# A change to a kernel

A Trainium2 kernel in raw Bass. Each change is traced through the code before it is run; then its result is given, and at the end why.

## The inputs

From the reference program:

~~~python
D_MODEL = 1024
BATCH = 1
SEQ = 1024
DEPTH = 2
N_EVEN = (DEPTH + 1) // 2
N_ODD = DEPTH // 2
POOL_WIDTH = D_MODEL // 2
POOL_WINDOWS = (2, 4, 8, 16)
POOL_GROUPS = len(POOL_WINDOWS)
POOL_GROUP_DIM = POOL_WIDTH // POOL_GROUPS
DIFF_WIDTH = D_MODEL // 2
DIFF_HEAD_DIM = 64
DIFF_HEADS = DIFF_WIDTH // (2 * DIFF_HEAD_DIM)
EVEN_INNER = POOL_WIDTH + DIFF_WIDTH
EVEN_IN_COLS = POOL_WIDTH + 3 * DIFF_WIDTH + EVEN_INNER
EVEN_SPLITS = (POOL_WIDTH, POOL_WIDTH + DIFF_WIDTH, POOL_WIDTH + 2 * DIFF_WIDTH, POOL_WIDTH + 3 * DIFF_WIDTH)
ATTN_BLOCK = 128
RET_HEADS = 8
RET_KEY_DIM = D_MODEL // RET_HEADS
RET_VAL_DIM = D_MODEL // RET_HEADS
RET_QK = RET_HEADS * RET_KEY_DIM
RET_INNER = RET_HEADS * RET_VAL_DIM
RET_IN_COLS = 2 * RET_QK + 2 * RET_INNER
RET_SPLITS = (RET_QK, 2 * RET_QK, 2 * RET_QK + RET_INNER)
RET_CHUNK = 128
EPS = 1e-6
kernel_name = "hybrid_pool_diffattn_retention_gated"
_drawn_inputs = setup_inputs
def setup_inputs(seed: int = 0) -> dict:
    key = jax.random.key(seed)
    ks = jax.random.split(key, 24)
    f32 = jnp.float32
    nrm = lambda k, shape, scale: jax.random.normal(k, shape, f32) * scale
    E, O = N_EVEN, N_ODD
    return {
        "x": jax.random.normal(ks[0], (BATCH, SEQ, D_MODEL), f32),
        "even_ln": 1.0 + nrm(ks[1], (E, D_MODEL), 0.05),
        "even_w_in": nrm(ks[2], (E, D_MODEL, EVEN_IN_COLS), D_MODEL ** -0.5),
        "even_pool_w": nrm(ks[3], (E, POOL_GROUPS, POOL_GROUP_DIM, POOL_GROUP_DIM), POOL_GROUP_DIM ** -0.5),
        "even_pool_scale": 1.0 + nrm(ks[4], (E, POOL_WIDTH), 0.1),
        "even_q_gain": 1.0 + nrm(ks[5], (E, DIFF_HEAD_DIM), 0.05),
        "even_k_gain": 1.0 + nrm(ks[6], (E, DIFF_HEAD_DIM), 0.05),
        "even_lam_q1": nrm(ks[7], (E, DIFF_HEAD_DIM), 0.1),
        "even_lam_k1": nrm(ks[8], (E, DIFF_HEAD_DIM), 0.1),
        "even_lam_q2": nrm(ks[9], (E, DIFF_HEAD_DIM), 0.1),
        "even_lam_k2": nrm(ks[10], (E, DIFF_HEAD_DIM), 0.1),
        "even_head_gain": 1.0 + nrm(ks[11], (E, 2 * DIFF_HEAD_DIM), 0.05),
        "even_w_out": nrm(ks[12], (E, EVEN_INNER, D_MODEL), EVEN_INNER ** -0.5),
        "odd_ln": 1.0 + nrm(ks[13], (O, D_MODEL), 0.05),
        "odd_w_in": nrm(ks[14], (O, D_MODEL, RET_IN_COLS), D_MODEL ** -0.5),
        "odd_norm_g": 1.0 + nrm(ks[15], (O, RET_INNER), 0.05),
        "odd_norm_b": nrm(ks[16], (O, RET_INNER), 0.02),
        "odd_w_out": nrm(ks[17], (O, RET_INNER, D_MODEL), RET_INNER ** -0.5),
    }
def setup_inputs(seed=0):
    import zlib
    import numpy as np
    out = dict(_drawn_inputs(seed))
    spreads = {}
    factors = {'even_q_gain': 3.042,
     'even_k_gain': 2.947,
     'even_lam_k1': 33.104,
     'even_lam_q2': 8.0,
     'even_lam_k2': 31.451,
     'even_head_gain': 2.743,
     'odd_norm_b': 6.076,
     'even_lam_q1': 8.0,
     'odd_norm_g': 2.935}
    for name, (base, spread) in spreads.items():
        noise = np.random.default_rng([zlib.crc32(name.encode()), seed]).standard_normal(out[name].shape)
        drawn = base * np.exp(spread * noise) if base else spread * noise
        out[name] = __import__('jax').numpy.asarray(drawn.astype(out[name].dtype))
    for name, factor in factors.items():
        out[name] = (out[name] * factor).astype(out[name].dtype)
    return out
~~~

## The kernel

This version passes the check below. Parts that the changes do not touch are left out, as marked.

~~~python
import concourse.bass as bass
from concourse import mybir
from contextlib import ExitStack
from functools import partial
import math
D = 1024
SEQ = 1024
P = 128
KT = D // P
NB = SEQ // P
HALF = 512
AH = 4
PG = 4
RH = 8
EPS = 1e-6
LAM_INIT = 0.8 - 0.6 * math.exp(0.0)
NEG = -1e30
OUT0 = 4 * AH + 2 * PG
IN1 = OUT0 + D // P
OUT1 = IN1 + 4 * RH
TILES = OUT1 + D // P
PHASE_TILE = (0, OUT0, IN1, OUT1)
K_ORDER = ([*range(KT)], [4, 5, 6, 7, 3, 2, 1, 0], [*range(KT)], [*range(KT)])
COLS = dict(g0=(0, 8), g1=(8, 8), pool_scale=(16, 4), q_gain=(20, 1), k_gain=(21, 1), head_gain=(22, 1),
            norm_g=(23, 8), norm_b=(31, 8), lam=(39, 256))
N_COLS = 295
CONST = dict(ident=(0, 128), causal=(128, 128), zeta=(256, 8), xi=(264, 8), decay=(272, 8),
             undecay=(280, 8), maps=(288, 2), ones=(290, 1), inv_count=(291, 64))
N_CONST = 355
WARM_UP = 4
Z_LAG = 3
def retention_tile(h, b):
    if h < Z_LAG:
        return 2 * IN1 + 6 * h + b - 2 if b >= 2 else None
    if h < RH:
        return 2 * IN1 + 6 * Z_LAG + 8 * (h - Z_LAG) + b
    return 2 * IN1 + 6 * Z_LAG + 8 * (RH - Z_LAG) + b if b < 2 * Z_LAG else None
def score_parts(b):
    keys = P * (b + 1)
    return [(c, min(HALF, keys - c)) for c in range(0, keys, HALF)]
def turn_parts(b):
    return [(k, min(4, b + 1 - k)) for k in range(0, b + 1, 4)]
def block_before(a, b, lag):
    n = NB * a + b - lag
    return (n // NB, n % NB) if 0 <= n < AH * NB else None
def numbered(keys):
    keys = list(keys)
    assert len(set(keys)) == len(keys)
    return {k: i + 1 for i, k in enumerate(keys)}
SCORES = numbered(("score", a, b, m, i) for a in range(AH) for b in range(NB) for m in range(2)
                  for i in range(len(score_parts(b))))
BLOCKS = numbered((a, b) for a in range(AH) for b in range(NB))
def turn_steps():
    for h in range(AH + 1):
        for b in range(NB):
            if block_before(h - 1, b, 1):
                a1, b1 = block_before(h - 1, b, 1)
                for i in range(len(turn_parts(b1))):
                    yield ("probs", a1, b1, i)
            if h == 0 and b == 3:
                yield ("stat", 0)
            if h == 0 and b == 4:
                yield from [("rms", 0, 0), ("rms", 0, 1)]
            if h >= 1 and b == 1:
                yield from [("v", h - 1, 0), ("v", h - 1, 1)]
            if b == 2 and h >= 2:
                yield from [("headout", h - 2, 0), ("headout", h - 2, 1)]
            if h < AH:
                if b == (4 if h else 5):
                    yield ("qstat", h)
                if b == 5:
                    yield ("kstat", h)
                if b == 6:
                    yield from [("qnorm", h, 0), ("qnorm", h, 1)]
                if b == 7:
                    yield from [("knorm", h, 0), ("knorm", h, 1)]
            if h == AH and b >= 3 and b % 2:
                yield from [("pool", (b - 3) // 2, 0), ("pool", (b - 3) // 2, 1)]
    for i in range(len(turn_parts(NB - 1))):
        yield ("probs", AH - 1, NB - 1, i)
    yield from [("pool", PG - 1, 0), ("pool", PG - 1, 1)]
    yield from [("headout", AH - 1, 0), ("headout", AH - 1, 1)]
    for h in range(RH + 1):
        for b in range(NB):
            if h == 0 and b == 4:
                yield ("stat", 1)
            if h == 0 and b == 5:
                yield from [("rms", 1, 0), ("rms", 1, 1)]
            if h >= 1 and b == 5:
                yield from [("ry", h - 1, 0), ("ry", h - 1, 1)]
            if b == 6 and h < RH:
                yield from [("rk", h, 0), ("rk", h, 1)]
            if b == 7 and h < RH:
                yield from [("rv", h, 0), ("rv", h, 1)]
TURN = numbered(turn_steps())
POWERS = numbered(
# ... lines 97 to 100 left out
WIDE = numbered([("zeros",), ("stat", 0)] + [(c, h) for h in range(AH) for c in "qk"] + [("stat", 1)])
GATES = numbered([("head", a) for a in range(AH)] + [("pool", i, f) for i in range(PG) for f in range(2)]
                 + [("ret", a) for a in range(RH - 1)] + [("ret", RH - 1, 0), ("ret", RH - 1, 1)])
RET_STEPS = ("scores0", "scores1", "add0", "add1", "out0", "out1")
def ret_step(a, name):
    return len(RET_STEPS) * a + RET_STEPS.index(name) + 1
def build_trunk(nc, xT, w_stream, cols_in, const_in, dist_in, pool_w_in, x1T, outT):
    fp32, f32r = mybir.dt.float32, mybir.dt.float32r
    ACT, ALU, AX = mybir.ActivationFunctionType, mybir.AluOpType, mybir.AxisListType
    with ExitStack() as ctx:
        def sb(name, shape, dt=fp32):
            return ctx.enter_context(nc.sbuf_tensor(name, shape, dt))
        def sem(name):
            return ctx.enter_context(nc.semaphore(name))
        x_hi = sb("x_hi", [P, KT, SEQ], f32r)
        x_lo = sb("x_lo", [P, KT, SEQ], f32r)
        state = sb("state", [P, KT, SEQ])
# ... lines 118 to 125 left out
        rms_sq = sb("rms_sq", [P, NB])
        squares = sb("squares", [P, SEQ])
        wide = sb("wide", [P, NB, P])
        qT = sb("qT", [P, 2, SEQ])
        kT = sb("kT", [P, 2, SEQ])
        vT = sb("vT", [P, SEQ])
        v = sb("v", [P, NB, P])
        alibi = sb("alibi", [P, SEQ])
# ... lines 134 to 158 left out
        def col(name, i=0, n=1):
            at, _ = COLS[name]
            return cols[:, at + i:at + i + n]
        def con(name, i=0, n=1):
            at, _ = CONST[name]
            return const[:, at + i:at + i + n]
        ident, causal = con("ident", 0, P), con("causal", 0, P)
        def chunks(ap):
            return ap.rearrange("p (n d) -> p n d", n=NB)
        r_qT, r_kT, r_v = qT[:, 0, :], kT[:, 0, :], v
        k_hat, r_state = chunks(probs[:, 0, 0, :]), chunks(probs[:, 0, 1, :])
        masked, y = chunks(probs[:, 1, 0, :]), chunks(probs[:, 1, 1, :])
        z_now = head_norm[:, :, :].rearrange("p n d -> p (n d)")
        z_last = head_out[:, :, :].rearrange("p n d -> p (n d)")
        residual = probs[:, 1].rearrange("p m (i s) -> p (m i) s", s=HALF)
        square_ring = probs[:, 0].rearrange("p m (i s) -> p (m i) s", s=HALF)
        u_raw, window_sum = (qT[:, 0, :], vT), (kT[:, 0, :], squares)
        pooled = head_norm[:, :, :].rearrange("p n d -> p (n d)")
        pool_gate = (qT[:, 0, :], vT)
        bank = [ctx.enter_context(nc.psum_tensor(f"bank{i}", [P, HALF], fp32)) for i in range(8)]
        ps_proj, ps_turn, ps_score, ps_out = bank[0:2], bank[2:4], bank[4:7], bank[7]
        ps_ret = dict(scores0=bank[4], scores1=bank[5], add0=bank[6], add1=bank[7], out0=bank[4], out1=bank[5])
# ... lines 181 to 202 left out
        s_first = sem("s_first")
# ... lines 204 to 206 left out
        s_exps = sem("s_exps")
        s_link = sem("s_link")
        s_sqh = sem("s_sqh")
        s_score = sem("s_score")
        s_biased = sem("s_biased")
        s_max = sem("s_max")
        s_exp = sem("s_exp")
# ... lines 214 to 217 left out
        s_pool = sem("s_pool")
# ... lines 219 to 223 left out
        def z_buffer(h, b):
            return z_last if b in (2, 3) else z_now
        def placed(t, f):
            return s_placed[f], t + 1
        def turned(key):
            n = TURN[key] - 1
            return s_turned[n % 2], n // 2 + 1
        def ready(phase, k, f):
            if phase == 0:
                return s_x[k][f], 16
            if phase == 1:
                return turned(("headout", k - PG, f)) if k >= PG else (s_mix0, 2 * (PG - 1 - k) + f + 1)
            if phase == 2:
                return placed(OUT0 + k, f)
            return s_mix, 2 * k + f + 1
        def half(f):
            return slice(f * HALF, (f + 1) * HALF)
        def tok(n):
            return slice(n * P, (n + 1) * P)
        block = ctx.enter_context(nc.Block())
        @block.sync
        def _(sp):
# ... lines 246 to 248 left out
            def load_weights(t):
                if t >= 2:
                    sp.wait_ge(s_wlo, t - 1)
                sp.dma_start(w_raw[:, t % 2], w_stream[t]).then_inc(s_raw[t % 2], 16)
# ... lines 253 to 258 left out
            for t in range(2, TILES + 4):
                if t < TILES:
                    load_weights(t)
                for layer, first, source in ((0, OUT0, xT_v), (1, OUT1, x1_v)):
# ... lines 263 to 274 left out
                    if 0 <= e < KT:
                        for f in range(2):
                            sp.wait_ge(*placed(first + e, f))
                            if layer:
                                sp.dma_start(out_v[:, e, half(f)], state[:, e, half(f)]).then_inc(s_out, 16)
                            else:
                                sp.dma_start(x1_v[:, e, half(f)], state[:, e, half(f)]).then_inc(s_x1, 16)
            sp.wait_ge(s_out, 16 * 2 * KT)
        @block.gpsimd
        def _(pool):
            nc.gpsimd.memset(minus_half[:], -0.5).then_inc(s_half, 1)
            pool.wait_ge(s_half, 1)
            def argument(key):
                if key[0] in ("head", "group"):
                    return s_powin, key[1] + 1 + (AH if key[0] == "group" else 0)
                return turned(key if key[0] == "stat" else (key[0] + "stat", key[1]))
            levels = [0]
            def windows(i):
                pool.wait_ge(*placed(OUT0 - 2 * PG + i, 1))
                if i:
                    pool.wait_ge(s_pool, i)
                for j in range(PG - i):
                    total, into, shift = window_sum[(j - 1) % 2] if j else u_raw[i % 2], window_sum[j % 2], 1 << j
                    nc.gpsimd.tensor_copy(into[:, 0:shift], total[:, 0:shift])
                    nc.gpsimd.tensor_tensor(into[:, shift:], total[:, shift:], total[:, 0:SEQ - shift],
                                            ALU.add).then_inc(s_level, 1)
                    levels[0] += 1
                    pool.wait_ge(s_level, levels[0])
            for key, i in POWERS.items():
                n = 16 if key[0] in ("q", "k") else NB
                pool.wait_ge(*argument(key))
                nc.gpsimd.tensor_tensor(pow_out[:, i % 2, 0:n], pow_in[:, 0:n], minus_half[:, 0:n],
                                        ALU.pow).then_inc(s_pow, 1)
# ... lines 308 to 311 left out
        def _(pe):
            def project(n, *steps):
                t, f = n // 2, n % 2
                if f == 0:
# ... lines 316 to 332 left out
            def turn_bank(key):
                n = TURN[key] - 1
                if n >= 2:
                    pe.wait_ge(s_turned[n % 2], n // 2)
                return ps_turn[n % 2]
            def turn4(key, source, *after):
                if after:
                    pe.wait_ge(*after)
                into = turn_bank(key)
                for i in range(4):
                    last = nc.tensor.transpose(into[:, tok(i)], source(i), ident)
                last.then_inc(s_turn, 1)
            def both_halves(name, *rest, source, after):
                return [partial(turn4, (name, *rest, f), lambda i, f=f: source(4 * f + i), *after) for f in range(2)]
            def turn_wide(name, *rest, column):
                return both_halves(name, *rest, source=lambda i: wide[:, i, :], after=(s_wide, WIDE[column]))
            def token_stats(layer):
                pe.wait_ge(s_acc, 2 * KT * (layer + 1))
                into = turn_bank(("stat", layer))
                for n in range(NB):
                    last = nc.tensor.matmul(into[:, n:n + 1], squares[:, tok(n)], con("ones"), start=True, stop=True)
                last.then_inc(s_turn, 1)
            def head_stats(name, h, squared):
                pe.wait_ge(s_sqh, squared)
                into = turn_bank((name, h))
                for n in range(NB):
                    last = nc.tensor.matmul(into[:, 2 * n:2 * n + 2], squares[:, tok(n)], con("maps", 0, 2),
                                            start=True, stop=True)
                last.then_inc(s_turn, 1)
            def scores(a, b):
                if b == 0:
                    pe.wait_ge(*turned(("knorm", a, 1)))
                for m in range(2):
                    rows = slice(64 * m, 64 * m + 64)
                    for i, (c, n) in enumerate(score_parts(b)):
                        step = SCORES["score", a, b, m, i]
                        if step > 3:
                            pe.wait_ge(s_biased, step - 3)
                        nc.tensor.matmul(ps_score[(step - 1) % 3][:, 0:n], qT[rows, a % 2, tok(b)],
                                         kT[rows, a % 2, c:c + n], start=True, stop=True).then_inc(s_score, 1)
            def turn_probs_part(a, b, i, k0, n):
                pe.wait_ge(s_comb, BLOCKS[a, b])
                into = turn_bank(("probs", a, b, i))
                for j in range(n):
                    last = nc.tensor.transpose(into[:, tok(j)], probs[:, b % 2, 0, tok(k0 + j)], ident)
                last.then_inc(s_turn, 1)
            def turn_probs(a, b):
                return [partial(turn_probs_part, a, b, i, k0, n) for i, (k0, n) in enumerate(turn_parts(b))]
            def values(a, b):
                if b == 0:
                    pe.wait_ge(*turned(("v", a, 0)))
                    pe.wait_ge(*turned(("v", a, 1)))
                pe.wait_ge(*turned(("probs", a, b, len(turn_parts(b)) - 1)))
                if BLOCKS[a, b] > 1:
                    pe.wait_ge(s_kept, BLOCKS[a, b] - 1)
                for k in range(b + 1):
                    last = nc.tensor.matmul(ps_out[:, 0:P], probsT[:, k, :], v[:, k, :],
                                            start=(k == 0), stop=(k == b))
                last.then_inc(s_av, 1)
            def turn_head_output(a):
                return both_halves("headout", a, source=lambda i: head_norm[:, i, :], after=(s_hnorm, a + 1))
            def pool_product(i, f):
                pe.wait_ge(s_pool, i + 1)
                nc.tensor.matmul(turn_bank(("pool", i, f))[:], pool_w[:, PG - 1 - i, :],
                                 pooled[:, half(f)], start=True, stop=True).then_inc(s_turn, 1)
            pe.wait_ge(s_wide, 1)
            for _ in range(WARM_UP):
                nc.tensor.matmul(ps_score[0][:], wide[:, 0, :], wide[:, 0:4, :], start=True, stop=True)
            for h in range(AH + 1):
                for b in range(NB):
                    if h == 0 and b == 2:
                        pe.wait_ge(s_small, 48)
                    if h >= 1 and b:
                        scores(h - 1, b)
                    if block_before(h - 1, b, 2):
                        values(*block_before(h - 1, b, 2))
                    steps = []
                    if h >= 1 and not b:
                        steps += [partial(scores, h - 1, b)]
                    if block_before(h - 1, b, 1):
                        steps += turn_probs(*block_before(h - 1, b, 1))
                    if h == 0 and b == 3:
                        steps += [partial(token_stats, 0)]
                    if h == 0 and b == 4:
                        steps += turn_wide("rms", 0, column=("stat", 0))
                    if h >= 1 and b == 1:
                        steps += both_halves("v", h - 1, source=lambda i: vT[:, tok(i)],
                                             after=placed(4 * h - 2, 1) if h >= 2 else (s_first, 3))
                    if h >= 2 and b == 2:
                        steps += turn_head_output(h - 2)
                    if h < AH and b == (4 if h else 5):
# ... lines 424 to 446 left out
            def outputs(a):
                for g in range(2):
                    pe.wait_ge(s_mask, 2 * a + g + 1)
                    pe.wait_ge(s_state, 2 * a + g + 1)
                    for n in range(4 * g, 4 * g + 4):
                        into = ps_ret[f"out{g}"][:, tok(n % 4)]
                        last = nc.tensor.matmul(into, masked[:, n, :], r_v[:, n, :], start=True, stop=(n == 0))
                        if n:
                            last = nc.tensor.matmul(into, r_qT[:, tok(n)], r_state[:, n - 1, :],
                                                    start=False, stop=True)
                    last.then_inc(s_ret, 1)
# ... lines 458 to 503 left out
        def _(act):
# ... lines 505 to 507 left out
            def weights_hi(t):
                if t < TILES:
                    act.wait_ge(s_raw[t % 2], 16 * (t // 2 + 1))
                    if t >= 2:
                        act.wait_ge(s_proj, 2 * (t - 1))
                    nc.scalar.copy(w_hi[:, t % 2], w_raw[:, t % 2]).then_inc(s_whi, 1)
            def split_hi(phase, f, tiles=range(KT)):
                if phase:
                    act.wait_ge(s_proj, 2 * PHASE_TILE[phase] - 1 + f)
                for i in tiles:
                    k = K_ORDER[phase][i]
                    act.wait_ge(*ready(phase, k, f))
                    if phase in (0, 2):
                        nc.scalar.activation(x_hi[:, k, half(f)], state[:, k, half(f)], ACT.Identity,
                                             scale=col("g0" if phase == 0 else "g1", k)).then_inc(s_xhi, 1)
                    else:
                        nc.scalar.copy(x_hi[:, k, half(f)], state[:, k, half(f)]).then_inc(s_xhi, 1)
            def token_square(n, layer, k, f):
                act.wait_ge(*ready(2 * layer, k, f))
                if n >= 4:
                    act.wait_ge(s_acc, n - 3)
                if n == 2 * KT:
                    act.wait_ge(s_turn, TURN["probs", AH - 1, NB - 2, 1])
                nc.scalar.activation(square_ring[:, n % 4, :], state[:, k, half(f)], ACT.Square).then_inc(s_sq, 1)
            def from_turn(key, n):
                act.wait_ge(s_turn, TURN[key])
                return ps_turn[(TURN[key] - 1) % 2][:, 0:n]
            def copy_turned(key, out):
                nc.scalar.copy(out, from_turn(key, out.free_size())).then_inc(turned(key)[0], 1)
            def scale_pooled(i):
                g = PG - 1 - i
                for f in range(2):
                    key = ("pool", i, f)
                    nc.scalar.activation(state[:, g, half(f)], from_turn(key, HALF), ACT.Identity,
                                         scale=col("pool_scale", g)).then_inc(turned(key)[0], 1)
            def copy_probs(a, b):
                if BLOCKS[a, b] > 1:
                    act.wait_ge(s_av, BLOCKS[a, b] - 1)
                for i, (k0, n) in enumerate(turn_parts(b)):
                    copy_turned(("probs", a, b, i), probsT[:, k0:k0 + n, :])
            def keep_values(a, b):
                act.wait_ge(s_av, BLOCKS[a, b])
                if b == 0:
                    if a >= 1:
                        act.wait_ge(s_hnorm, a)
                act.wait_ge(s_kept, BLOCKS[a, b] - 1) if BLOCKS[a, b] > 1 else None
                nc.scalar.activation(junk_act[:], ps_out[:, 0:P], ACT.Square, accum_out=head_sq[:, a % 2, b:b + 1])
                nc.scalar.copy(head_out[:, b, :], ps_out[:, 0:P]).then_inc(s_kept, 1)
            act.wait_ge(s_half, 1)
            nc.scalar.activation(junk_act[:, 0:16], minus_half[:], ACT.Identity)
# ... lines 558 to 561 left out
            for h in range(AH + 1):
                a = h - 1
                for b in range(NB):
                    if h >= 1 and b == 0:
                        act.wait_ge(*placed(4 * a + 3, 1))
                        nc.scalar.activation(state[:, PG + a, :], state[:, PG + a, :], ACT.Silu).then_inc(s_gate, 1)
                    if h >= 1:
                        act.wait_ge(s_max, BLOCKS[a, b])
                        for m in range(2):
                            here = probs[:, b % 2, m, 0:P * (b + 1)]
                            last = nc.scalar.activation(
                                here, here, ACT.Exp, bias=neg_max[:, b % 2, m:m + 1],
                                accum_out=row_sum1[:, b % 2:b % 2 + 1] if m else row_sum0[:, a % 2, b:b + 1])
                        last.then_inc(s_exp, 1)
                        if block_before(a, b, 2):
                            keep_values(*block_before(a, b, 2))
                    if b % 2 == 0:
                        weights_hi(4 * h + b // 2 + 1)
                    if h == 0 and b in (0, 2):
                        for n in range(4) if b == 0 else range(4, 2 * KT):
# ... lines 582 to 588 left out
                    if h < AH and b in ((3, 4) if h else (4, 5)):
                        i = b - 3 if h else b - 4
                        act.wait_ge(*placed(4 * h + i, 1) if h else (s_first, i + 1))
                        act.wait_ge(s_turn, TURN[("qstat", h) if i else ("kstat", h - 1) if h else ("stat", 0)])
                        nc.scalar.activation(squares[:], (kT if i else qT)[:, h % 2, :],
                                             ACT.Square).then_inc(s_sqh, 1)
                    if block_before(a, b, 1):
                        copy_probs(*block_before(a, b, 1))
                    if h == AH and b >= 3 and b % 2:
                        scale_pooled((b - 3) // 2)
                    if h >= 1 and b == 1:
                        if h >= 2:
                            act.wait_ge(s_av, BLOCKS[h - 2, NB - 1])
                        for f in range(2):
                            copy_turned(("v", a, f), v[:, 4 * f:4 * f + 4, :])
            for j in range(2 * PG):
                if j % 2 == 0:
                    weights_hi(OUT0 - PG + j // 2 + 1)
                if j < 2:
# ... lines 608 to 612 left out
                if j == 2 * PG - 1:
                    split_hi(1, 0)
                act.wait_ge(*placed(OUT0 - PG + j // 2, j % 2))
                gate = pool_gate[j // 2 % 2][:, half(j % 2)]
                nc.scalar.activation(gate, gate, ACT.Silu).then_inc(s_gate, 1)
# ... lines 618 to 677 left out
        def _(dve):
            links = [0]
            def link(ins):
                links[0] += 1
                ins.then_inc(s_link, 1)
                dve.wait_ge(s_link, links[0])
            def weights_lo(t):
                if t < TILES:
                    dve.wait_ge(s_whi, t + 1)
                    nc.vector.tensor_tensor(w_lo[:, t % 2], w_raw[:, t % 2], w_hi[:, t % 2].bitcast(fp32),
                                            ALU.subtract).then_inc(s_wlo, 1)
            def split_lo(phase, f, tiles=range(KT)):
                for i in tiles:
                    k = K_ORDER[phase][i]
                    dve.wait_ge(s_xhi, 2 * KT * phase + KT * f + i + 1)
                    x, hi, lo = state[:, k, half(f)], x_hi[:, k, half(f)].bitcast(fp32), x_lo[:, k, half(f)]
                    if phase in (0, 2):
                        nc.vector.scalar_tensor_tensor(lo, x, col("g0" if phase == 0 else "g1", k), hi,
                                                       ALU.mult, ALU.subtract).then_inc(s_xlo, 1)
                    else:
                        nc.vector.tensor_tensor(lo, x, hi, ALU.subtract).then_inc(s_xlo, 1)
            def add_square(n, k, f):
                dve.wait_ge(s_sq, n + 1)
                total, sq = squares[:, half(f)], square_ring[:, n % 4, :]
                if k == 0:
                    nc.vector.tensor_copy(total, sq).then_inc(s_acc, 1)
                else:
                    dve.wait_ge(s_acc, n)
                    nc.vector.tensor_tensor(total, total, sq, ALU.add).then_inc(s_acc, 1)
            def from_turn(key, n=HALF):
                dve.wait_ge(s_turn, TURN[key])
                return ps_turn[(TURN[key] - 1) % 2][:, 0:n]
            def pow_of(key, n):
                dve.wait_ge(s_pow, POWERS[key])
                return pow_out[:, POWERS[key] % 2, 0:n]
            def pow_slot(key, n):
                if POWERS[key] > 1:
                    dve.wait_ge(s_pow, POWERS[key] - 1)
                return pow_in[:, 0:n]
            def times_rms(n, out):
                dve.wait_ge(s_proj, n + 1)
                nc.vector.tensor_tensor(out, ps_proj[n % 2][:], rms[:, half(n % 2)], ALU.mult).then_inc(s_placed[n % 2], 1)
            def token_stats(layer):
                key = ("stat", layer)
                nc.vector.tensor_scalar(pow_slot(key, NB), from_turn(key, NB), 1.0 / D, EPS, ALU.mult,
                                        ALU.add).then_inc(turned(key)[0], 1)
                r = pow_of(key, NB)
                nc.vector.tensor_copy(rms_col[:], r)
                nc.vector.tensor_tensor(rms_sq[:], r, r, ALU.mult)
                if layer:
                    dve.wait_ge(s_turn, TURN["knorm", AH - 1, 1])
                nc.vector.tensor_copy(wide[:], r.unsqueeze(2).to_broadcast([P, NB, P])).then_inc(s_wide, 1)
            def head_stats(name, key):
                nc.vector.tensor_scalar(pow_slot(key, 16), from_turn(name, 16), 1.0 / 64, EPS, ALU.mult,
                                        ALU.add).then_inc(turned(name)[0], 1)
            def head_wide(key, used):
                dve.wait_ge(s_turn, TURN[used])
                nc.vector.tensor_copy(wide[:].rearrange("p n (m c) -> p (n m) c", m=2),
                                      pow_of(key, 16).unsqueeze(2).to_broadcast([P, 16, 64])).then_inc(s_wide, 1)
            def normalise(name, h, x, gain):
                for f in range(2):
                    key = (name, h, f)
                    here = x[:, h % 2, half(f)]
                    nc.vector.scalar_tensor_tensor(here, here, gain, from_turn(key), ALU.mult,
                                                   ALU.mult).then_inc(turned(key)[0], 1)
            def biased_scores(a, b):
                if b == 0:
                    if a:
                        dve.wait_ge(s_biased, SCORES["score", a - 1, NB - 1, 1, 1])
                    link(nc.vector.tensor_scalar(alibi[:], alibi[:], 0.25, None, ALU.mult))
                parts = score_parts(b)
                now = BLOCKS[a, b]
                if now > 2:
                    ab, bb = (a, b - 2) if b >= 2 else (a - 1, b + NB - 2)
                    dve.wait_ge(s_turn, TURN["probs", ab, bb, len(turn_parts(bb)) - 1])
                    dve.wait_ge(s_comb, now - 2)
                for m in range(2):
                    for i, (c, n) in enumerate(parts):
                        step = SCORES["score", a, b, m, i]
                        dve.wait_ge(s_score, step)
                        at = SEQ - P - P * b + c
                        nc.vector.tensor_tensor_reduce(
                            out=probs[:, b % 2, m, c:c + n], in0=ps_score[(step - 1) % 3][:, 0:n],
                            in1=alibi[:, at:at + n], scale=1.0, scalar=-3.0e38, op0=ALU.add, op1=ALU.max,
                            accum_out=row_max[:, b % 2, m, i:i + 1]).then_inc(s_biased, 1)
                dve.wait_ge(s_biased, step)
                nc.vector.tensor_reduce(neg_max[:, b % 2, :], row_max[:, b % 2, :, 0:len(parts)], axis=AX.X,
                                        op=ALU.max, negate=True).then_inc(s_max, 1)
            def combine(a, b):
                dve.wait_ge(s_exp, BLOCKS[a, b])
                s = b % 2
                link(nc.vector.reciprocal(ratio[:, s, 0:1], row_sum1[:, s:s + 1]))
                link(nc.vector.scalar_tensor_tensor(ratio[:, s, 1:2], row_sum0[:, a % 2, b:b + 1], ratio[:, s, 0:1],
                                                    neg_lam[:], ALU.mult, ALU.mult))
                keys = P * (b + 1)
                nc.vector.scalar_tensor_tensor(probs[:, s, 0, 0:keys], probs[:, s, 1, 0:keys], ratio[:, s, 1:2],
                                               probs[:, s, 0, 0:keys], ALU.mult, ALU.add).then_inc(s_comb, 1)
            def head_power(a):
                dve.wait_ge(s_kept, BLOCKS[a, NB - 1])
                total = row_sum0[:, a % 2, :]
                link(nc.vector.scalar_tensor_tensor(tiny[:, 0:NB], total, EPS, total, ALU.mult, ALU.mult))
                nc.vector.scalar_tensor_tensor(pow_slot(("head", a), NB), head_sq[:, a % 2, :], 1.0 / P, tiny[:, 0:NB],
                                               ALU.mult, ALU.add).then_inc(s_powin, 1)
            def head_normalise(a):
                f = pow_of(("head", a), NB)
                if a:
                    dve.wait_ge(s_turn, TURN[("pool", PG - 1, 1) if a == AH - 1 else ("headout", a - 1, 1)])
                nc.vector.tensor_tensor(head_norm[:], head_out[:], f.unsqueeze(2).to_broadcast([P, NB, P]),
                                        ALU.mult).then_inc(s_hnorm, 1)
            def head_gate(a):
                dve.wait_ge(s_gate, GATES["head", a])
                for f in range(2):
                    key, gate = ("headout", a, f), state[:, PG + a, half(f)]
                    nc.vector.scalar_tensor_tensor(gate, from_turn(key), head_gain[:], gate, ALU.mult,
                                                   ALU.mult).then_inc(turned(key)[0], 1)
            def pool_group(i):
                g = PG - 1 - i
                dve.wait_ge(s_level, sum(range(PG - i, PG + 1)))
                u, total, out, few = u_raw[i % 2], window_sum[g % 2], pooled, 16
                dve.wait_ge(s_turn, TURN[("pool", i - 1, 1) if i else ("headout", AH - 2, 1)])
                nc.vector.scalar_tensor_tensor(out[:, few:], total[:, few:], 1.0 / (2 << g), u[:, few:],
                                               ALU.mult, ALU.subtract)
                link(nc.vector.tensor_tensor(tiny[:], total[:, 0:few], con("inv_count", few * g, few), ALU.mult))
                nc.vector.tensor_tensor(out[:, 0:few], tiny[:], u[:, 0:few], ALU.subtract).then_inc(s_pool, 1)
                dve.wait_ge(s_pool, i + 1)
            def gate_pooled(i, f):
                dve.wait_ge(s_gate, GATES["pool", i, f])
                dve.wait_ge(*turned(("pool", i, f)))
                x = state[:, PG - 1 - i, half(f)]
                nc.vector.tensor_tensor(x, x, pool_gate[i % 2][:, half(f)], ALU.mult).then_inc(s_mix0, 1)
                dve.wait_ge(s_mix0, 2 * i + f + 1)
            def gate_output(i, b):
                dve.wait_ge(s_gate, GATES["ret", i])
                dve.wait_ge(*turned(("ry", i, 1)))
                for f in range(2):
                    x = state[:, i, half(f)]
                    nc.vector.tensor_tensor(x, x, z_buffer(RH, b)[:, half(f)], ALU.mult).then_inc(s_mix, 1)
            def gate_last(f):
                dve.wait_ge(s_gate, GATES["ret", RH - 1, f])
                dve.wait_ge(*turned(("ry", RH - 1, f)))
                x = state[:, RH - 1, half(f)]
                nc.vector.tensor_tensor(x, x, z_now[:, half(f)], ALU.mult).then_inc(s_mix, 1)
            def add_residual(n, layer):
                t, f = n // 2, n % 2
                d = t - (OUT1 if layer else OUT0)
                slot = 2 * (d % 2) + f
                dve.wait_ge(s_proj, n + 1)
                dve.wait_ge(s_res[slot], 16 * (4 * layer + d // 2 + 1))
                nc.vector.tensor_tensor(state[:, d, half(f)], ps_proj[f][:], residual[:, slot, :],
                                        ALU.add).then_inc(s_placed[f], 1)
# ... lines 828 to 832 left out
            for h in range(AH + 1):
                a = h - 1
                for b in range(NB):
                    if h >= 1:
                        biased_scores(a, b)
                    if b == 2 and a >= 1:
                        head_normalise(a - 1)
                    if h >= 1:
                        combine(a, b)
                    if b % 2 == 0:
                        weights_lo(4 * h + b // 2 + 1)
                    if h == AH:
                        into = u_raw[b // 2 % 2]
                    else:
                        into = (qT[:, h % 2, :], kT[:, h % 2, :], vT, state[:, PG + h, :])[b // 2]
                    if h == 0 and b < 6:
                        dve.wait_ge(s_proj, b + 1)
                        nc.vector.tensor_copy(into[:, half(b % 2)], ps_proj[b % 2][:]).then_inc(s_placed[b % 2], 1)
                        for n in (range(3), range(3, 8), range(8, 2 * KT))[b] if b < 3 else ():
                            add_square(n, n % KT, n // KT)
# ... lines 853 to 859 left out
                    if h == 0 and b == 4:
                        dve.wait_ge(*turned(("rms", 0, 1)))
                    if h == 0 and b in (4, 5):
                        for i, x in ((0, qT[:, 0, :]), (1, kT[:, 0, :])) if b == 4 else ((2, vT[:]),):
                            dve.wait_ge(*placed(i, 1))
                            nc.vector.tensor_tensor(x, x, rms[:], ALU.mult).then_inc(s_first, 1)
                    if h == 0 and b == 4:
                        for m in range(2):
# ... lines 868 to 884 left out
                    if h < AH:
# ... lines 886 to 891 left out
                            normalise("qnorm", h, qT, q_gain[:])
                            head_wide(("k", h), ("qnorm", h, 1))
                        if b == 7:
                            normalise("knorm", h, kT, col("k_gain"))
            for j in range(2 * PG):
                if j == 2:
                    head_normalise(AH - 1)
                if j % 2 == 0:
# ... lines 900 to 1010 left out
    def put(name, value):
        at, n = CONST[name]
        const[:, at:at + n] = value
# ... lines 1014 to 1026 left out
def kernel(x, even_ln, even_w_in, even_pool_w, even_pool_scale, even_q_gain, even_k_gain,
# ... lines 1028 to 1032 left out
    def column_tiles(w, starts):
        w4 = np.asarray(w[0]).reshape(KT, P, -1)
        return [np.ascontiguousarray(w4[:, :, c:c + P].transpose(1, 0, 2)) for c in starts]
# ... lines 1036 to 1048 left out
    def by_partition(a):
        return np.asarray(a[0]).reshape(-1, P).T
# ... lines 1051 to 1061 left out
    args = [nc.dram_tensor(f"in_{name}", a.shape, fp32, kind="ExternalInput").ap() for name, a in arrays.items()]
    x1T = nc.dram_tensor("x1T_dram", (D, SEQ), fp32, kind="Internal").ap()
    outT = nc.dram_tensor("outT_dram", (D, SEQ), fp32, kind="ExternalOutput").ap()
# ... lines 1065 to 1068 left out
~~~

## The check

Each version is built for the chip and then run in the instruction-level simulator with its race detector on. The run must end, and the outputs must be finite and agree with the reference within bounds. A version can fail by a data race, a semaphore race, a deadlock, NaN or inf, wrong values, a read of memory that it has not written, or a refusal by the build. The simulator fills memory that was never written with NaN and refuses most reads of bytes that still belong to an earlier tile.

## Change 1, to the kernel above

~~~diff
--- before.py
+++ after.py
@@ -27,6 +27,7 @@
 CONST = dict(ident=(0, 128), causal=(128, 128), zeta=(256, 8), xi=(264, 8), decay=(272, 8),
              undecay=(280, 8), maps=(288, 2), ones=(290, 1), inv_count=(291, 64))
 N_CONST = 355
+MIN_COLUMNS = 256
 WARM_UP = 4
 Z_LAG = 3
 def retention_tile(h, b):
@@ -49,10 +50,13 @@
     return {k: i + 1 for i, k in enumerate(keys)}
 SCORES = numbered(("score", a, b, m, i) for a in range(AH) for b in range(NB) for m in range(2)
                   for i in range(len(score_parts(b))))
+SPLITS = numbered((a, x, f) for a in range(AH) for f in range(2) for x in "qk")
 BLOCKS = numbered((a, b) for a in range(AH) for b in range(NB))
 def turn_steps():
     for h in range(AH + 1):
         for b in range(NB):
+            if h >= 1 and b == 1:
+                yield from [("v", h - 1, 0), ("v", h - 1, 1)]
             if block_before(h - 1, b, 1):
                 a1, b1 = block_before(h - 1, b, 1)
                 for i in range(len(turn_parts(b1))):
@@ -61,8 +65,6 @@
                 yield ("stat", 0)
             if h == 0 and b == 4:
                 yield from [("rms", 0, 0), ("rms", 0, 1)]
-            if h >= 1 and b == 1:
-                yield from [("v", h - 1, 0), ("v", h - 1, 1)]
             if b == 2 and h >= 2:
                 yield from [("headout", h - 2, 0), ("headout", h - 2, 1)]
             if h < AH:
@@ -126,8 +128,11 @@
         rms_sq = sb("rms_sq", [P, NB])
         squares = sb("squares", [P, SEQ])
         wide = sb("wide", [P, NB, P])
-        qT = sb("qT", [P, 2, SEQ])
-        kT = sb("kT", [P, 2, SEQ])
+        qT = sb("qT", [P, SEQ])
+        kT = sb("kT", [P, SEQ])
+        q_split = sb("q_split", [P, 2, SEQ], f32r)
+        k_twice = sb("k_twice", [P, 2, SEQ], f32r)
+        k_low = sb("k_low", [P, SEQ], f32r)
         vT = sb("vT", [P, SEQ])
         v = sb("v", [P, NB, P])
         alibi = sb("alibi", [P, SEQ])
@@ -165,16 +170,16 @@
         ident, causal = con("ident", 0, P), con("causal", 0, P)
         def chunks(ap):
             return ap.rearrange("p (n d) -> p n d", n=NB)
-        r_qT, r_kT, r_v = qT[:, 0, :], kT[:, 0, :], v
+        r_qT, r_kT, r_v = qT, kT, v
         k_hat, r_state = chunks(probs[:, 0, 0, :]), chunks(probs[:, 0, 1, :])
         masked, y = chunks(probs[:, 1, 0, :]), chunks(probs[:, 1, 1, :])
         z_now = head_norm[:, :, :].rearrange("p n d -> p (n d)")
         z_last = head_out[:, :, :].rearrange("p n d -> p (n d)")
         residual = probs[:, 1].rearrange("p m (i s) -> p (m i) s", s=HALF)
         square_ring = probs[:, 0].rearrange("p m (i s) -> p (m i) s", s=HALF)
-        u_raw, window_sum = (qT[:, 0, :], vT), (kT[:, 0, :], squares)
+        u_raw, window_sum = (qT, vT), (kT, squares)
         pooled = head_norm[:, :, :].rearrange("p n d -> p (n d)")
-        pool_gate = (qT[:, 0, :], vT)
+        pool_gate = (qT, vT)
         bank = [ctx.enter_context(nc.psum_tensor(f"bank{i}", [P, HALF], fp32)) for i in range(8)]
         ps_proj, ps_turn, ps_score, ps_out = bank[0:2], bank[2:4], bank[4:7], bank[7]
         ps_ret = dict(scores0=bank[4], scores1=bank[5], add0=bank[6], add1=bank[7], out0=bank[4], out1=bank[5])
@@ -207,6 +212,8 @@
         s_exps = sem("s_exps")
         s_link = sem("s_link")
         s_sqh = sem("s_sqh")
+        s_shi = sem("s_shi")
+        s_slo = sem("s_slo")
         s_score = sem("s_score")
         s_biased = sem("s_biased")
         s_max = sem("s_max")
@@ -291,8 +298,7 @@
             levels = [0]
             def windows(i):
                 pool.wait_ge(*placed(OUT0 - 2 * PG + i, 1))
-                if i:
-                    pool.wait_ge(s_pool, i)
+                pool.wait_ge(*(s_pool, i) if i else (s_slo, SPLITS[AH - 1, "k", 1]))
                 for j in range(PG - i):
                     total, into, shift = window_sum[(j - 1) % 2] if j else u_raw[i % 2], window_sum[j % 2], 1 << j
                     nc.gpsimd.tensor_copy(into[:, 0:shift], total[:, 0:shift])
@@ -361,15 +367,20 @@
                 last.then_inc(s_turn, 1)
             def scores(a, b):
                 if b == 0:
-                    pe.wait_ge(*turned(("knorm", a, 1)))
+                    pe.wait_ge(s_slo, SPLITS[a, "k", 0])
+                if b == NB // 2:
+                    pe.wait_ge(s_slo, SPLITS[a, "k", 1])
                 for m in range(2):
                     rows = slice(64 * m, 64 * m + 64)
                     for i, (c, n) in enumerate(score_parts(b)):
                         step = SCORES["score", a, b, m, i]
                         if step > 3:
                             pe.wait_ge(s_biased, step - 3)
-                        nc.tensor.matmul(ps_score[(step - 1) % 3][:, 0:n], qT[rows, a % 2, tok(b)],
-                                         kT[rows, a % 2, c:c + n], start=True, stop=True).then_inc(s_score, 1)
+                        n = max(n, MIN_COLUMNS)
+                        into = ps_score[(step - 1) % 3][:, 0:n]
+                        nc.tensor.matmul(into, q_split[:, m, tok(b)], k_twice[:, m, c:c + n], start=True, stop=False)
+                        nc.tensor.matmul(into, q_split[rows, m, tok(b)], k_low[rows, c:c + n],
+                                         start=False, stop=True).then_inc(s_score, 1)
             def turn_probs_part(a, b, i, k0, n):
                 pe.wait_ge(s_comb, BLOCKS[a, b])
                 into = turn_bank(("probs", a, b, i))
@@ -407,17 +418,17 @@
                     if block_before(h - 1, b, 2):
                         values(*block_before(h - 1, b, 2))
                     steps = []
-                    if h >= 1 and not b:
-                        steps += [partial(scores, h - 1, b)]
+                    if h >= 1 and b == 1:
+                        steps += both_halves("v", h - 1, source=lambda i: vT[:, tok(i)],
+                                             after=placed(4 * h - 2, 1) if h >= 2 else (s_first, 3))
                     if block_before(h - 1, b, 1):
                         steps += turn_probs(*block_before(h - 1, b, 1))
+                    if h >= 1 and b == 0:
+                        steps += [partial(scores, h - 1, 0)]
                     if h == 0 and b == 3:
                         steps += [partial(token_stats, 0)]
                     if h == 0 and b == 4:
                         steps += turn_wide("rms", 0, column=("stat", 0))
-                    if h >= 1 and b == 1:
-                        steps += both_halves("v", h - 1, source=lambda i: vT[:, tok(i)],
-                                             after=placed(4 * h - 2, 1) if h >= 2 else (s_first, 3))
                     if h >= 2 and b == 2:
                         steps += turn_head_output(h - 2)
                     if h < AH and b == (4 if h else 5):
@@ -534,6 +545,19 @@
                 return ps_turn[(TURN[key] - 1) % 2][:, 0:n]
             def copy_turned(key, out):
                 nc.scalar.copy(out, from_turn(key, out.free_size())).then_inc(turned(key)[0], 1)
+            def split_qk_hi(a, x, f):
+                if a:
+                    act.wait_ge(s_score, SCORES["score", a - 1, NB - 1, 1, 1])
+                act.wait_ge(*turned((x + "norm", a, f)))
+                for m in range(2):
+                    rows = slice(64 * m, 64 * m + 64)
+                    others = slice(64 - 64 * m, 128 - 64 * m)
+                    if x == "q":
+                        last = nc.scalar.copy(q_split[rows, m, half(f)], qT[rows, half(f)])
+                    else:
+                        nc.scalar.copy(k_twice[rows, m, half(f)], kT[rows, half(f)])
+                        last = nc.scalar.copy(k_twice[others, m, half(f)], kT[rows, half(f)])
+                last.then_inc(s_shi, 1)
             def scale_pooled(i):
                 g = PG - 1 - i
                 for f in range(2):
@@ -575,6 +599,10 @@
                         last.then_inc(s_exp, 1)
                         if block_before(a, b, 2):
                             keep_values(*block_before(a, b, 2))
+                    if h < AH and b == 7:
+                        split_qk_hi(h, "q", 0)
+                    if h >= 1 and b == 0:
+                        split_qk_hi(a, "q", 1)
                     if b % 2 == 0:
                         weights_hi(4 * h + b // 2 + 1)
                     if h == 0 and b in (0, 2):
@@ -590,17 +618,21 @@
                         i = b - 3 if h else b - 4
                         act.wait_ge(*placed(4 * h + i, 1) if h else (s_first, i + 1))
                         act.wait_ge(s_turn, TURN[("qstat", h) if i else ("kstat", h - 1) if h else ("stat", 0)])
-                        nc.scalar.activation(squares[:], (kT if i else qT)[:, h % 2, :],
+                        nc.scalar.activation(squares[:], (kT if i else qT)[:],
                                              ACT.Square).then_inc(s_sqh, 1)
-                    if block_before(a, b, 1):
-                        copy_probs(*block_before(a, b, 1))
-                    if h == AH and b >= 3 and b % 2:
-                        scale_pooled((b - 3) // 2)
                     if h >= 1 and b == 1:
                         if h >= 2:
                             act.wait_ge(s_av, BLOCKS[h - 2, NB - 1])
                         for f in range(2):
                             copy_turned(("v", a, f), v[:, 4 * f:4 * f + 4, :])
+                    if block_before(a, b, 1):
+                        copy_probs(*block_before(a, b, 1))
+                    if h == AH and b >= 3 and b % 2:
+                        scale_pooled((b - 3) // 2)
+                    if h < AH and b == 7:
+                        split_qk_hi(h, "k", 0)
+                    if h >= 1 and b == 1:
+                        split_qk_hi(a, "k", 1)
             for j in range(2 * PG):
                 if j % 2 == 0:
                     weights_hi(OUT0 - PG + j // 2 + 1)
@@ -737,9 +769,21 @@
             def normalise(name, h, x, gain):
                 for f in range(2):
                     key = (name, h, f)
-                    here = x[:, h % 2, half(f)]
+                    here = x[:, half(f)]
                     nc.vector.scalar_tensor_tensor(here, here, gain, from_turn(key), ALU.mult,
                                                    ALU.mult).then_inc(turned(key)[0], 1)
+            def split_qk_lo(a, x, f):
+                dve.wait_ge(s_shi, SPLITS[a, x, f])
+                for m in range(2):
+                    rows = slice(64 * m, 64 * m + 64)
+                    others = slice(64 - 64 * m, 128 - 64 * m)
+                    if x == "q":
+                        last = nc.vector.tensor_tensor(q_split[others, m, half(f)], qT[rows, half(f)],
+                                                       q_split[rows, m, half(f)].bitcast(fp32), ALU.subtract)
+                    else:
+                        last = nc.vector.tensor_tensor(k_low[rows, half(f)], kT[rows, half(f)],
+                                                       k_twice[rows, m, half(f)].bitcast(fp32), ALU.subtract)
+                last.then_inc(s_slo, 1)
             def biased_scores(a, b):
                 if b == 0:
                     if a:
@@ -833,8 +877,14 @@
             for h in range(AH + 1):
                 a = h - 1
                 for b in range(NB):
+                    if h < AH and b == 7:
+                        split_qk_lo(h, "q", 0)
+                    if h >= 1 and b == 0:
+                        split_qk_lo(a, "q", 1)
                     if h >= 1:
                         biased_scores(a, b)
+                    if h >= 1 and b == 1:
+                        split_qk_lo(a, "k", 1)
                     if b == 2 and a >= 1:
                         head_normalise(a - 1)
                     if h >= 1:
@@ -844,7 +894,9 @@
                     if h == AH:
                         into = u_raw[b // 2 % 2]
                     else:
-                        into = (qT[:, h % 2, :], kT[:, h % 2, :], vT, state[:, PG + h, :])[b // 2]
+                        into = (qT, kT, vT, state[:, PG + h, :])[b // 2]
+                    if 1 <= h < AH and b < 4 or h == AH and b < 2:
+                        dve.wait_ge(s_slo, SPLITS[a, "qk"[b // 2], b % 2])
                     if h == 0 and b < 6:
                         dve.wait_ge(s_proj, b + 1)
                         nc.vector.tensor_copy(into[:, half(b % 2)], ps_proj[b % 2][:]).then_inc(s_placed[b % 2], 1)
@@ -860,7 +912,7 @@
                     if h == 0 and b == 4:
                         dve.wait_ge(*turned(("rms", 0, 1)))
                     if h == 0 and b in (4, 5):
-                        for i, x in ((0, qT[:, 0, :]), (1, kT[:, 0, :])) if b == 4 else ((2, vT[:]),):
+                        for i, x in ((0, qT[:]), (1, kT[:])) if b == 4 else ((2, vT[:]),):
                             dve.wait_ge(*placed(i, 1))
                             nc.vector.tensor_tensor(x, x, rms[:], ALU.mult).then_inc(s_first, 1)
                     if h == 0 and b == 4:
@@ -893,6 +945,7 @@
                             head_wide(("k", h), ("qnorm", h, 1))
                         if b == 7:
                             normalise("knorm", h, kT, col("k_gain"))
+                            split_qk_lo(h, "k", 0)
             for j in range(2 * PG):
                 if j == 2:
                     head_normalise(AH - 1)
~~~

### Trace

1. The hunks, in diff order.
   - `MIN_COLUMNS = 256` is new.
   - `SPLITS` numbers (head, x, half). `turn_steps` moves "v" ahead of "probs" at b == 1.
   - `qT` and `kT` lose their two-head axis. `q_split`, `k_twice` and `k_low` are added as f32r. The aliases `r_qT`, `u_raw`, `window_sum` and `pool_gate` follow.
   - Semaphores `s_shi` and `s_slo` are new.
   - GpSimd `windows(0)` gains a wait on `s_slo`.
   - PE `scores` becomes two matmuls per part in one of banks 4 to 6, at least 256 columns wide. The PE loop reorders "v", probs turns and block 0 scores.
   - ACT gains `split_qk_hi` at four places. The v copy moves before `copy_probs`.
   - DVE gains `split_qk_lo` at four places, plus a wait on `s_slo` before refilling `qT`/`kT`.

2. `SPLITS` numbering. The generator runs a, then f, then x, and the key is (a, x, f). For head 0: q0 = 1, k0 = 2, q1 = 3, k1 = 4. Head 1 gives 5 to 8, and the last entry is 16. ACT's calls run q0 and k0 at b == 7 of pass h, then q1 at b == 0 and k1 at b == 1 of pass h+1. DVE's calls have the same order, so counts and keys agree.

3. Are the widened columns in bounds and written? At b = 0 the part (0, 128) becomes 0:256, inside half 0, covered by `SPLITS[a, "k", 0]`. At b = 4 the second part (512, 128) becomes 512:768, in half 1, covered by the added wait at `b == NB // 2`. At b = 7 the parts are 0:512 and 512:1024. All fit one 512-column bank, and DVE still reads only the original n columns. This closes.

4. Is the split product right? For m = 0, `q_split` rows 0-63 hold the rounded q and rows 64-127 hold `qT[rows]` minus it. `k_twice` holds the rounded k in both row halves. The first matmul therefore gives hi·hi + lo·hi. The second adds q hi · `k_low` on the same 64 rows with `start=False`. For m = 1 the halves swap consistently. DVE's two SBUF inputs start at the same partition `rows`, so the different-quadrant hazard in the Trainium skill's VectorE page does not arise; only the output starts elsewhere. The arithmetic closes.

5. Does the first matmul's `start=True` disturb another open group? Each step's group has a bank of the three score banks to itself until `s_biased` reaches step - 3, so no second group is open there. `s_score` sits on the second matmul, and the Trainium skill's TensorE page states that matmuls complete in program order. This closes.

6. Does single-buffering `qT` lose data? DVE refills at b = 0, 1, 2, 3 after `dve.wait_ge(s_slo, SPLITS[a, "qk"[b // 2], b % 2])`. Each `s_slo` count follows the matching `s_shi`, which follows ACT's reads. `windows(0)` overwrites `kT` after count 16. Ordering closes, provided those increments are reached.

7. Are they reached? Pass h = 0, b = 7 first. DVE waits `s_shi` >= 1. ACT has no exponentials in this pass, and its `split_qk_hi(0, "q", 0)` waits only for `turned(("qnorm", 0, 0))`. That increment comes from DVE's q normalisation, whose guard is left out; turn step `b == 6` and its position before the `b == 7` branch put it earlier. Then DVE runs knorm and ACT does k0, giving `s_shi` = 2 and `s_slo` = 2. Nothing printed blocks here.

8. Pass h = 1, b = 0, so a = 0. DVE's loop body begins:
   `if h >= 1 and b == 0: split_qk_lo(a, "q", 1)`
   and its first act is `dve.wait_ge(s_shi, SPLITS[a, x, f])`, with value 3. Only afterwards comes `biased_scores(a, b)`, which holds the one `then_inc(s_max, 1)` printed.
   
   ACT at the same place runs the Silu of the head gate, then `act.wait_ge(s_max, BLOCKS[a, b])` with value 1, then two exponentials, and only after that block:
   `if h >= 1 and b == 0: split_qk_hi(a, "q", 1)`, whose last copy makes `s_shi` 3.

9. Could anything else bring either count? Only `split_qk_hi` increments `s_shi` among the printed lines, and its two earlier calls, q0 and k0 at h = 0, leave it at 2. `s_max` is 0, since `biased_scores` has not run in pass h = 0 (guard `if h >= 1`). DVE needs `s_shi` = 3 before it can produce `s_max` = 1, and ACT needs `s_max` = 1 before it can produce `s_shi` = 3. Each wait sits in its engine's own in-order stream; the Trainium skill's PSUM page calls ScalarE and VectorE queues strict FIFO. PE does not break the ring: `scores(0, 0)` needs only `s_slo` >= 2 and can finish, but it increments `s_score`, not `s_max`. The ring is closed on every schedule.

10. Does the same shape recur? At h = 1, b = 7, DVE's `split_qk_lo(1, "q", 0)` wants `s_shi` 5 ahead of `biased_scores(0, 7)`. ACT delivers 5 after `s_max` >= 8. ACT's split also waits for `s_score` >= 24, and step 24 on PE needs `s_biased` >= 21, the first reduction of that same block. This is a second ring, independent of the first. The call at b == 1 is different: there `split_qk_lo(a, "k", 1)` stands after `biased_scores`, so ACT's exponentials are already fed and that place does not block by itself.

11. Remaining places. The v move is mirrored in `turn_steps`, PE and ACT, so the turn numbering keeps its order. SBUF grows by 12 KiB per partition (16 KiB becomes 28 KiB); many allocations are left out, so the total cannot be formed. ACT's copies into `others` start at partition 0 or 64, from sources at 64 or 0, and no rule on the Trainium skill's pages forbids that shift.

12. Weighing. No data error was found in the split itself. The one fault met is the wait order at h = 1, b = 0: DVE holds the producer of `s_max` behind `s_shi`, and ACT holds the producer of `s_shi` behind `s_max`. It does not depend on timing and comes before any output is stored. The forecast is a deadlock; the only earlier competitor would be a build refusal over space, which cannot be totalled.

Verdict before the run: it deadlocks (chance of passing: 3 in 100).

### Result

The version deadlocked.

~~~text
DeadlockException: Deadlock detected!
simulate(): machine quiescent with 39 timeline(s) still parked — deadlock:
  core 0 I-351: parked on SemWait { wait: SyncWait { sync_type: semaphore, id: 137, ant_name: Some("s_turned1"), wait_mode: sem_ge_imm, wait_value: Some(8), wait_reg: None }, receive_overhead_ns: 35 }
  core 0 I-6052: parked on SemWait { wait: SyncWait { sync_type: semaphore, id: 154, ant_name: Some("s_max"), wait_mode: sem_ge_imm, wait_value: Some(1), wait_reg: None }, receive_overhead_ns: 8 }
[cut]
~~~

## Trying a fix

Step 8 found this: the parked wait for `s_max` at 1 is ACT's first exponential block, while DVE waits for `s_shi` at 3. A repair must put `biased_scores` first; moving DVE's splits below it also opens step 10's ring at `b == 7`, which moving ACT's would not.

~~~diff
--- before.py
+++ after.py
@@ -878,10 +878,10 @@
                 a = h - 1
                 for b in range(NB):
+                    if h >= 1:
+                        biased_scores(a, b)
                     if h < AH and b == 7:
                         split_qk_lo(h, "q", 0)
                     if h >= 1 and b == 0:
                         split_qk_lo(a, "q", 1)
-                    if h >= 1:
-                        biased_scores(a, b)
                     if h >= 1 and b == 1:
                         split_qk_lo(a, "k", 1)
~~~

`biased_scores(a, 0)` needs only scores fed by `s_slo` at q0 and k0, which pass `b == 7` already gave, so `s_max` rises, ACT reaches its split and `s_shi` follows. At `b == 7` the last score and the exponentials are fed before DVE waits. The order of the `SPLITS` counts is unchanged, and no space is added. The remaining risk is a race or a wrong value in lines that the deadlock kept from running. Chance of passing: 86 in 100.

The patched version passed the check.

The run confirms that both waits can now be met and that no fault lay behind them in the simulator; the patched version was not run on a chip. It cures the fault, giving up the early place of DVE's two q splits. The q0 move was not tested alone. "A repair must put `biased_scores` first" holds only for `b == 7`, and there only with ACT's `s_score` wait left as written: at `b == 0`, moving ACT's q1 split above its wait for `s_max` would open the ring too. "needs only scores" is false for a >= 1: `biased_scores(a, 0)` also waits for the last score step of head a - 1 on `s_biased`, and for `s_turn` and `s_comb`.

## Why change 1 failed

The deciding rule is wait order in two in-order streams: the two engines may not each hold the increment that the other waits for behind a wait that only the other's held increment can meet. It comes from the code's order and from the Trainium skill's PSUM page on strict FIFO queues. Before the change PE read `qT` and `kT` after one wait for knorm, so DVE reached `biased_scores` with no `s_shi` wait. Unsatisfiable waits would hang a chip too; not run there.

The trace in hindsight. The trace's forecast was right, and steps 8 and 9 decided it.

Step 12's "The one fault met" is false: step 10 had correctly found a second ring. The failing version stopped before reaching it. The patched version lacks it, since q0's DVE split at `b == 7` now follows `biased_scores`, and its run passes through that place.

Step 7 rested on a left-out guard for qnorm. The failing run settles the space doubt, since the build finished.

Step 5 names the wrong count: a group keeps its bank until `s_biased` reaches its own step, and step - 3 is the count that its first matmul waits for. Its conclusion stands.

To carry over. When a producer and consumer pair is added to two in-order engines that already hand work to each other, compare where each new wait and increment stands relative to the old handshake in the same loop trip. Here that was `s_shi` against `s_max`.
